# A change to a kernel

A Trainium2 kernel in raw Bass. Each change is traced through the code before it is run; then its result is given, and at the end why.

## The inputs

From the reference program:

~~~python
D_MODEL = 1024
BATCH = 1
SEQ = 256
DEPTH = 2
HEAD_DIM = 64
N_ATTN_HEADS = 8
N_KV_HEADS = 2
GQA_GROUP = N_ATTN_HEADS // N_KV_HEADS
ATTN_WIDTH = N_ATTN_HEADS * HEAD_DIM
KV_WIDTH = N_KV_HEADS * HEAD_DIM
ROPE_DIM = HEAD_DIM // 4
ROPE_THETA = 500000.0
DILATED_PATTERNS = ((128, 1), (512, 4), (2048, 16))
ATTN_BLOCK = 128
SSM_HEAD_DIM = 64
SSM_HEADS = 16
SSM_INNER = SSM_HEADS * SSM_HEAD_DIM
SSM_GROUPS = 2
D_STATE = 128
CONV_WIDTH = 4
CHUNK = 128
CONV_CH = SSM_INNER + 2 * SSM_GROUPS * D_STATE
MIX_WIDTH = ATTN_WIDTH + SSM_INNER
Q_END = ATTN_WIDTH
K_END = Q_END + KV_WIDTH
V_END = K_END + KV_WIDTH
Z_END = V_END + SSM_INNER
XBC_END = Z_END + CONV_CH
IN_PROJ = XBC_END + SSM_HEADS
FFN_HIDDEN = ((8 * D_MODEL + 3 * 256 - 1) // (3 * 256)) * 256
EPS = 1e-5
DEPTH_2 = 4
N_HEADS = D_MODEL // HEAD_DIM
D_FF = 2816
NORM_EPS = 1e-6
N_MIXERS = 3
REL_BUCKETS = 32
REL_MAX_DIST = 1024
QBLK = 128
A_KV_HEADS = 2
A_WINDOW = 128
B_KV_GROUPS = 4
CMP_LEN = 32
def setup_inputs(seed=0):
    out = dict(first_inputs(seed))
    for name, value in second_inputs(seed + 1).items():
        if name != "x":
            out[name + "_2"] = value
    return out
def setup_inputs(seed=0):
    import zlib
    import numpy as np
    out = dict(_drawn_inputs(seed))
    spreads = {}
    factors = {}
    for name, (base, spread) in spreads.items():
        noise = np.random.default_rng([zlib.crc32(name.encode()), seed]).standard_normal(out[name].shape)
        drawn = base * np.exp(spread * noise) if base else spread * noise
        out[name] = __import__('jax').numpy.asarray(drawn.astype(out[name].dtype))
    for name, factor in factors.items():
        out[name] = (out[name] * factor).astype(out[name].dtype)
    return out
~~~

## The kernel

This version passes the check below. Parts that the changes do not touch are left out, as marked.

~~~python
import math
from contextlib import ExitStack
import numpy as np
import concourse.bass as bass
from concourse import mybir
F32 = mybir.dt.float32
F32R = mybir.dt.float32r
I32 = mybir.dt.int32
ALU = mybir.AluOpType
ACT = mybir.ActivationFunctionType
AX_X = mybir.AxisListType.X
P = 128
SEQ = 256
NT = SEQ // P
D = 1024
KT = D // P
# ... lines 17 to 38 left out
NCMP = (SEQ - CMP_LEN) // CMP_STRIDE + 1
# ... lines 40 to 122 left out
def build_block(nc, T, out, stages):
    a = b = units = pairs = proj = gains = dups = outs = pre = post = 0
    for k, s in enumerate(stages):
        s.k = k
        s.a0, s.b0, s.unit0, s.pair0, s.proj0 = a, b, units, pairs, proj
        s.gain0, s.dup0, s.out0, s.pre, s.post = gains, dups, outs, pre, post
        outs += s.kind != "final"
        pre += s.kind != "final"
# ... lines 131 to 140 left out
            dups += DUPS[s.kind]
    A_TOTAL, B_TOTAL = a, b
    ctx = ExitStack()
    with ctx:
        def sb(name, shape, dt=F32):
            return ctx.enter_context(nc.sbuf_tensor(name, shape, dt))
        def sem(name):
# ... lines 148 to 154 stand in the diff
        raw_b = sb("raw_b", [P, 2, SLOT_B])
        hi_b, lo_b = sb("hi_b", [P, 2, SLOT_B], F32R), sb("lo_b", [P, 2, SLOT_B], F32R)
        h_hi, h_lo = sb("h_hi", [P, 2, SEQ], F32R), sb("h_lo", [P, 2, SEQ], F32R)
        const = sb("const", [P, KEPT_COLS])
        cols = sb("cols", [P, 4, P])
        small = sb("small", [P, SMALL])
        arena = sb("arena", [P, 18432])
# ... lines 162 to 172 left out
        def ar(at, width):
            assert at + width <= 18432
            return arena[:, at:at + width]
# ... lines 176 to 178 left out
        qT2 = ar(9216, 2048).rearrange("p (u t) -> p u t", u=8)
        kT2 = ar(11264, 2048).rearrange("p (u t) -> p u t", u=8)
        v2 = ar(13312, 2048).rearrange("p (t d) -> p t d", t=NT)
        probs = [ar(at, 768).rearrange("p (h c) -> p h c", h=2) for at in (15360, 16128, 6144)]
        probT = ar(16896, 1536).rearrange("p (b c) -> p b c", b=2)
        junk = ar(16896, 1024)
# ... lines 185 to 190 stand in the diff
        kcd = ar(16384, 128).rearrange("p (g h n) -> p g h n", g=BG, h=2)
        vcb = ar(14912, 256).rearrange("p (g d) -> p g d", g=BG)
        gates = ar(15168, 96).rearrange("p (t c) -> p t c", t=NT)
        craw = ar(15360, 1024).rearrange("p (m u t) -> p m u t", m=2, u=2)
        zsh = ar(16896, 4 * 272).rearrange("p (g t) -> p g t", g=BG)
        zpos = [ar(6144, 1024), ar(7168, 1024)]
# ... lines 197 to 204 left out
        conv = ar(8192, CT * SEQ).rearrange("p (c t) -> p c t", c=CT)
# ... lines 206 to 244 left out
        ones = sm(128)
        hid2, cmx, cden, gexp = shared[:, 0:128], shared[:, 128:160], shared[:, 160:192], shared[:, 192:288]
        rtab = sm(16)
        acc = ctx.enter_context(nc.psum_tensor("acc", [P, 4, 512], F32))
        gu = ctx.enter_context(nc.psum_tensor("gu", [P, 2, 512], F32))
        tp = ctx.enter_context(nc.psum_tensor("tp", [P, 2, 512], F32))
        accx = acc[:, :, :].rearrange("p (t h) n -> p t (h n)", t=NT)
        a_full = [sem("a_full0"), sem("a_full1")]
        b_full = [sem("b_full0"), sem("b_full1")]
        a_hi, a_lo, a_used = sem("a_hi"), sem("a_lo"), sem("a_used")
        b_hi, b_lo, b_used = sem("b_hi"), sem("b_lo"), sem("b_used")
        x_ready = [sem("x_ready0"), sem("x_ready1")]
        loaded, cols_ps, rows_ps = sem("loaded"), sem("cols_ps"), sem("rows_ps")
        angles, setup_dve, setup_act, bias_row_ready = sem("angles"), sem("setup_dve"), sem("setup_act"), sem("bias_row_ready")
        scratch_out, scratch_in = sem("scratch_out"), sem("scratch_in")
        out_done, post_sq = sem("out_done"), sem("post_sq")
# ... lines 261 to 267 stand in the diff
        score_ready, soft_ready, exp_ready, rden_ready, prob_ready = sem("score_ready"), sem("soft_ready"), sem("exp_ready"), sem("rden_ready"), sem("prob_ready")
        pt_ready, pt_whole, pt_act, pt_dve = sem("pt_ready"), sem("pt_whole"), sem("pt_act"), sem("pt_dve")
        o_ready, o_hi, o_lo = sem("o_ready"), sem("o_hi"), sem("o_lo")
        rope_pe, rope_dve = sem("rope_pe"), sem("rope_dve")
        tap3, conved, silued = sem("tap3"), sem("conved"), sem("silued")
        x_turned, xs_act, xs_dve, bc_half, bc_out = sem("x_turned"), sem("xs_act"), sem("xs_dve"), sem("bc_half"), sem("bc_out")
        dt_neg, dt_exp, dt_one, dt_log, dt_done = sem("dt_neg"), sem("dt_exp"), sem("dt_one"), sem("dt_log"), sem("dt_done")
        cs_ps, cs_out, decays, xdec_ready = sem("cs_ps"), sem("cs_out"), sem("decays"), sem("xdec_ready")
        row_ps, seg_ready, seg_exp, m_ready = sem("row_ps"), sem("seg_ready"), sem("seg_exp"), sem("m_ready")
        state_ps, state_out, ydiag_ps, yoff_ps = sem("state_ps"), sem("state_out"), sem("ydiag_ps"), sem("yoff_ps")
        skip_ready, y_ready = sem("skip_ready"), sem("y_ready")
        zsh_clear, zsh_full, w2_full = sem("zsh_clear"), sem("zsh_full"), sem("w2_full")
        z_ready, z_hi, z_lo = sem("z_ready"), sem("z_hi"), sem("z_lo")
        cmp_hid, hid_turned, hid_out, hid_rep = sem("cmp_hid"), sem("hid_turned"), sem("hid_out"), sem("hid_rep")
        cmp_kv, ckv_out = sem("cmp_kv"), sem("ckv_out")
        cmp_s, cmp_sub, cmp_exp, cmp_p = sem("cmp_s"), sem("cmp_sub"), sem("cmp_exp"), sem("cmp_p")
        cmp_pt, cmp_pt_out = sem("cmp_pt"), sem("cmp_pt_out")
        flip_ready, flip_act, final_sq = sem("flip_ready"), sem("flip_act"), sem("final_sq")
        stored = sem("stored")
# ... lines 287 to 328 left out
        def hi_slot_a(act, n, width=256, par=None):
            par = n % 2 if par is None else par
            act.wait_ge(a_full[par], fills(n, par, 32))
            if not isinstance(n, int) or n >= 2:
                act.wait_ge(a_used, n - 1)
            nc.scalar.activation(a_view(hi_a, par)[:, :, 0:width], a_view(raw_a, par)[:, :, 0:width],
                                 ACT.Copy).then_inc(a_hi, 1)
# ... lines 336 to 344 left out
        def hi_slot_b(act, m, par):
# ... lines 346 to 348 left out
            nc.scalar.activation(hi_b[:, par, :], raw_b[:, par, :], ACT.Copy).then_inc(b_hi, 1)
# ... lines 350 to 357 left out
        turn_bank = acc[:, :, :].rearrange("p (t h) (k c) -> p t h k c", t=NT, k=4)
        turn_others = [gu[:, 0, :], gu[:, 1, :], tp[:, 0, :], tp[:, 1, :]]
        def turn_y_pe(pe, L):
            for tt in range(NT):
                pe.wait_ge(yn_ready, 2 * L + tt + 1)
                for kt in range(KT):
# ... lines 364 to 367 left out
        def turn_y_act(act, L, col):
            for q in range(4):
                act.wait_ge(yturned, 4 * L + q + 1)
                for e in range(2):
                    kt = 2 * q + e
                    ins = nc.scalar.activation(oT_hi[:, 4 + kt, :], turn_others[q][:, e * 256:(e + 1) * 256],
                                               ACT.Copy, scale=col(kt))
# ... lines 375 to 403 left out
        def keep_warm(n):
            for _ in range(n):
                nc.tensor.matmul(tp[:, 0, 0:P], ident, C("flip"), start=True, stop=True)
# ... lines 407 to 415 left out
        def pre_act(act, s):
            col = pre_col(s)
            for t in range(NT):
                for h in range(2):
                    act.wait_ge(turned, 4 * s.pre + 2 * t + h + 1)
                    if t == 0 and h == 0 and s.k == 0:
                        wait_x(act, s, 0, 0)
                    for kt in range(4 * h, 4 * h + 4):
                        ins = nc.scalar.activation(xT_hi[:, kt, t * P:(t + 1) * P], turn_bank[:, t, h, kt % 4, :],
                                                   ACT.Copy, scale=col(kt))
                    ins.then_inc(turn_hi, 1)
                square_x(act, s, t)
            if s.k and stages[s.k - 1].kind in ("A", "C"):
                ahead_a(hi_slot_a, act, s.a0 + 1)
        def square_x(act, s, t):
            wait_x(act, s, t, 1)
            act.drain()
            nc.scalar.activation(junk, x[:, t, :], ACT.Square, scale=D ** -0.5, accum_out=ssx[:, t:t + 1]).then_inc(sq_act, 1)
        def by_t(v):
# ... lines 435 to 441 stand in the diff
                dve.wait_ge(turn_hi, 4 * s.pre + 2 + h + 1)
                for kt in range(4 * h, 4 * h + 4):
                    ins = nc.vector.scalar_tensor_tensor(by_t(xT_lo[:, kt, :]), turn_bank[:, :, h, kt % 4, :],
                                                         col(kt), by_t(xT_hi[:, kt, :].bitcast(F32)), ALU.mult, ALU.subtract)
                ins.then_inc(turn_lo, 1)
            dve.wait_ge(rstdx_ready, 2 * s.pre + 2)
            if s.kind == "B":
                nc.vector.tensor_scalar(nrstdx, rstdx, -1.0, None, ALU.mult)
            for t in range(NT):
                ins = nc.vector.tensor_scalar(diag[:, t, :], ident, rstdx[:, t:t + 1], None, ALU.mult)
            ins.then_inc(diag_ready, 1)
            if s.kind == "ffn":
                lo_slot_b(dve, s.b0, 0)
            ahead_a(lo_slot_a, dve, s.a0 + 1)
# ... lines 456 to 462 stand in the diff
        def wait_out(eng, s, t, c):
            if 2 * t + c < 3:
                eng.wait_ge(out_done, 3 * s.out0 + 2 * t + c + 1)
            elif s.kind == "ffn":
                eng.wait_ge(b_used, s.b0 + FT)
            else:
                eng.wait_ge(a_used, s.a0 + KINDS[s.kind][1])
        def post_act(act, s):
# ... lines 471 to 473 left out
            for t in range(NT):
                for c in range(2):
                    wait_out(act, s, t, c)
                    nc.scalar.activation(junk[:, c * 512:(c + 1) * 512], acc[:, 2 * t + c, :], ACT.Square, scale=scale,
                                         accum_out=ssy[:, 2 * t + c:2 * t + c + 1]).then_inc(post_sq, 1)
                act.drain()
        def post_dve(dve, s):
            def half(v, t, c):
                return v[:, t, c * 512:(c + 1) * 512]
            if not added_norm(s):
                for t in range(NT):
                    for c in range(2):
                        wait_out(dve, s, t, c)
                        if s.kind == "ffn":
                            ins = nc.vector.scalar_tensor_tensor(half(x, t, c), acc[:, 2 * t + c, :], rstdx[:, t:t + 1], half(x, t, c),
                                                                 ALU.mult, ALU.add)
                        else:
                            ins = nc.vector.tensor_tensor(half(x, t, c), acc[:, 2 * t + c, :], half(x, t, c), ALU.add)
# ... lines 492 to 495 left out
            for t in range(NT):
                dve.wait_ge(post_sq, e + 2 * t + 1)
                nc.vector.tensor_tensor(half(xn, t, 0), acc[:, 2 * t, :], gain_b[:, 0:512], ALU.mult)
                dve.wait_ge(post_sq, e + 2 * t + 2)
                nc.vector.tensor_tensor(half(xn, t, 1), acc[:, 2 * t + 1, :], gain_b[:, 512:1024], ALU.mult)
                dve.wait_ge(rstdy_ready, 2 * s.post + t + 1)
                dve.drain()
# ... lines 503 to 540 stand in the diff
                for c in range(2):
                    for i, (l, w) in enumerate(((lhs_hi, w_hi), (lhs_hi, w_lo), (lhs_lo, w_hi))):
                        mm = nc.tensor.matmul(acc[:, 2 * t + c, :], l[:, t * P:(t + 1) * P], w[:, c * 512:(c + 1) * 512],
                                              start=(start and i == 0), stop=(stop and i == 2))
                    if stop and 2 * t + c < 3:
                        mm.then_inc(out_done, 1)
            return mm
        def ffn_out_pe(pe, m, pm, start=False, stop=False):
            pe.wait_ge(hid_lo, m + 1)
            pe.wait_ge(b_lo, m + 1)
            down_pe(h_hi[:, pm, :], h_lo[:, pm, :], hi_b[:, pm, :], lo_b[:, pm, :], start, stop).then_inc(b_used, 1)
# ... lines 552 to 564 left out
        def ffn_last_pe(pe, s):
            def bank_pe(pm, t, c, stop):
                w = slice(c * 512, (c + 1) * 512)
                for i, (l, r) in enumerate(((h_hi, hi_b), (h_hi, lo_b), (h_lo, hi_b))):
                    mm = nc.tensor.matmul(acc[:, 2 * t + c, :], l[:, pm, t * P:(t + 1) * P], r[:, pm, w],
# ... lines 570 to 572 left out
            pe.wait_ge(hid_lo, m + 1)
            pe.wait_ge(b_lo, m + 1)
            for t, c in ((0, 0), (0, 1), (1, 0)):
                bank_pe(0, t, c, False)
            pe.wait_ge(hid_lo, m + 2)
            pe.wait_ge(b_lo, m + 2)
            for c in range(2):
                bank_pe(1, 0, c, True).then_inc(out_done, 1)
            bank_pe(0, 1, 1, False).then_inc(b_used, 1)
# ... lines 582 to 590 stand in the diff
                act.wait_ge(b_used, m - 1)
            nc.scalar.activation(h_hi[:, pm, :], hh32[:, pm, :], ACT.Copy).then_inc(hid_hi, 1)
            if more_a:
                hi_slot_a(act, n + 2, par=pa)
# ... lines 595 to 607 stand in the diff
            if more_a and more_b:
                lo_slot_a(dve, n + 2, par=pa)
            if more_b:
                lo_slot_b(dve, m + 1, 1 - pm)
        def ffn_tiles(eng, s, tile):
            def pair(i, more_a, end):
                for e in range(2):
# ... lines 615 to 625 left out
        def ffn_dve(dve, s):
            pre_dve(dve, s)
            dve.wait_ge(rb_ready, s.pre + 1)
            ffn_tiles(dve, s, ffn_tile_dve)
            post_dve(dve, s)
        def ffn_sync(sp, s):
# ... lines 632 to 639 left out
            def tile(n, m, j, pa, pm):
# ... lines 641 to 647 left out
                sp.dma_start(raw_b[:, pm, :], down[bass.ds(j * P, P), :]).then_inc(b_full[pm], 16)
# ... lines 649 to 676 left out
        def proj_pe(pe, s, i):
            n, p, mode, width = s.a0 + i, s.proj0 + i, proj_modes(s)[i], slot_words(s, i)
            bank = gu[:, p % 2, :]
            w_hi, w_lo = a_view(hi_a, n), a_view(lo_a, n)
            jobs = []
            if mode == "f":
                jobs = [("f", e * 256, e * P, P) for e in range(2)]
            elif mode == "m":
                jobs = [("f", 0, 0, P)] + [("t", 256 + t * P, P, P, t) for t in range(NT)]
            else:
                jobs = [("t", t * 256, 0, width, t) for t in range(NT)]
            pe.wait_ge(a_lo, n + 1)
# ... lines 689 to 695 stand in the diff
                for kt in range(KT):
                    wh, wl = w_hi[:, kt, c0:c0 + w], w_lo[:, kt, c0:c0 + w]
                    first, last = kt == 0, kt == KT - 1
                    if job[0] == "f":
                        o = bank[:, o0:o0 + 256]
                        nc.tensor.matmul(o, wh, xT_hi[:, kt, :], start=first, stop=False)
                        nc.tensor.matmul(o, wh, xT_lo[:, kt, :], start=False, stop=False)
                        mm = nc.tensor.matmul(o, wl, xT_hi[:, kt, :], start=False, stop=last)
                    else:
                        o, t = bank[:, o0:o0 + w], job[4]
                        xh, xl = xT_hi[:, kt, t * P:(t + 1) * P], xT_lo[:, kt, t * P:(t + 1) * P]
# ... lines 707 to 709 left out
            mm.then_inc(a_used, 1)
        def proj_done(eng, p):
            eng.wait_ge(proj_out[p % 2], p // 2 + 1)
        def evacuate(eng, s, i, copy):
            n, p = s.a0 + i, s.proj0 + i
            eng.wait_ge(a_used, n + 1)
            copy(gu[:, p % 2, :]).then_inc(proj_out[p % 2], 1)
        def scaled(out, bank, rows=slice(0, P)):
            n = out.shape[1]
            return nc.vector.tensor_tensor(out, bank.rearrange("p (u t) -> p u t", u=n),
                                           rb[rows, :].unsqueeze(1).broadcast_to([out.shape[0], n, SEQ]), ALU.mult)
        def by_token(out, bank, func=ACT.Copy, factor=None):
# ... lines 722 to 724 left out
        def out_pe(pe, s, slots):
            n_out = OUT_SLOTS[s.kind]
            first = s.a0 + KINDS[s.kind][1] - n_out
            for r in slots:
# ... lines 729 to 734 left out
                if r == n_out - 1:
                    last_out_pe(s, n, r).then_inc(a_used, 1)
# ... lines 737 to 741 left out
                mm.then_inc(a_used, 1)
        def last_out_pe(s, n, r):
            for t in range(NT):
                for c in range(2):
                    for e in range(2):
# ... lines 747 to 749 left out
                        w_hi, w_lo = hi_a[:, n % 2, w], lo_a[:, n % 2, w]
                        for i, (l, w) in enumerate(((l_hi, w_hi), (l_hi, w_lo), (l_lo, w_hi))):
                            mm = nc.tensor.matmul(acc[:, 2 * t + c, :], l, w, start=False, stop=(e == 1 and i == 2))
# ... lines 753 to 778 left out
        def scores_pe(pe, s, w):
# ... lines 780 to 784 left out
            for hh in range(2):
                r = slice(64 * hh, 64 * hh + 64)
                bank = acc[:, 2 * (g % 2) + hh, :]
# ... lines 788 to 790 left out
        def turn_probs_pe(pe, s, w):
# ... lines 792 to 795 left out
            for hh in range(2):
                for t in range(NT):
                    mm = nc.tensor.transpose(gu[:, 0, hh * 256 + t * P:hh * 256 + (t + 1) * P],
# ... lines 799 to 802 left out
            for hh in range(2):
                mm = nc.tensor.transpose(gu[:, 1, hh * P:(hh + 1) * P], probs[g % 3][:, hh, 256:384], ident)
            mm.then_inc(pt_ready, 1)
        def values_pe(pe, s, w):
# ... lines 807 to 814 left out
            for hh, c in ((0, c0), (1, c1)):
                r = slice(64 * hh, 64 * hh + 64)
                bank = tp[r, o % 2, :]
# ... lines 818 to 858 left out
        def attention_act(act, s, steps):
            W, nb = n_units(s), branches(s)
            for k in steps:
                if 0 <= k - 2 < W:
                    g = s.unit0 + k - 2
                    act.wait_ge(pt_ready, 2 * split_units(s, k - 2) - 1)
                    nc.scalar.activation(probT[:, g % 2, 0:512], gu[:, 0, :], ACT.Copy).then_inc(pt_act, 1)
# ... lines 866 to 879 left out
                if 0 <= k - 2 < W and (k - 2) % nb == nb - 1:
# ... lines 881 to 883 left out
                    nc.scalar.activation(oT_hi[:, u, :], tp[:, o % 2, 0:256], ACT.Copy).then_inc(o_hi, 1)
        def soft_dve(dve, s, k):
# ... lines 886 to 888 left out
            nc.vector.scalar_tensor_tensor(prob, acc[:, 2 * b:2 * b + 2, 0:384], HD ** -0.5, unit(s, k)[4],
                                           ALU.mult, ALU.add)
            dve.drain()
            soft_max_dve(dve, s, k)
        def soft_max_dve(dve, s, k):
            g = s.unit0 + k
            b, prob = g % 2, probs[g % 3]
            if s.kind == "A":
                nc.vector.tensor_tensor(prob[:, :, 128:256], prob[:, :, 128:256],
                                        C("window").unsqueeze(1).broadcast_to([P, 2, P]), ALU.add)
# ... lines 899 to 902 left out
            if s.kind == "A":
# ... lines 904 to 908 left out
                ins = nc.vector.tensor_tensor(sarg[:, b, :].rearrange("p (h t) -> p h t", h=2), n4, sk, ALU.add)
            ins.then_inc(soft_ready, 1)
        def rden_dve(dve, s, w):
# ... lines 912 to 914 left out
            if s.kind == "A":
                nc.vector.tensor_tensor(den[:, b, :], den[:, b, :], esink[:, b, :], ALU.add)
# ... lines 917 to 934 left out
        def attention_dve(dve, s, steps):
            W, nb = n_units(s), branches(s)
            for k in steps:
# ... lines 938 to 941 left out
                if 0 <= k - 2 < W:
                    g = s.unit0 + k - 2
                    dve.wait_ge(pt_ready, 2 * split_units(s, k - 2))
                    nc.vector.tensor_copy(probT[:, g % 2, 512:768], gu[:, 1, 0:256]).then_inc(pt_dve, 1)
                if 0 <= k - 3 < W and (k - 3) % nb == nb - 1:
# ... lines 947 to 949 left out
                    nc.vector.tensor_tensor(oT_lo[:, u, :], tp[:, o % 2, 0:256], oT_hi[:, u, :].bitcast(F32),
# ... lines 951 to 959 left out
        def half_keys(kt, c, bank):
            low, high = slice(0, 64), slice(64, 128)
            nc.vector.tensor_tensor(kt[low, c, :], bank[low, 0:256], rb[low, :], ALU.mult)
            return nc.vector.tensor_tensor(kt[high, c + 1, :], bank[high, 0:256], rb[high, :], ALU.mult)
# ... lines 964 to 990 left out
        turn_flat = tp[:, :, :].rearrange("p b c -> p (b c)")[:, 0:768]
        def score_banks(s, w):
            late = s.kind == "A" and w >= 5
            return (gu[:, 0, :], gu[:, 1, :]) if late else (acc[:, 2 * (w % 2), :], acc[:, 2 * (w % 2) + 1, :])
# ... lines 995 to 1019 left out
        def woven_turn_pe(pe, s, w):
# ... lines 1021 to 1026 left out
            for hh in range(2):
                for t in range(NT):
                    nc.tensor.transpose(tp[:, 0, hh * 256 + t * P:hh * 256 + (t + 1) * P],
                                        probs[g % 3][:, hh, t * P:(t + 1) * P], ident)
            for hh in range(2):
                mm = nc.tensor.transpose(tp[:, 1, hh * P:(hh + 1) * P], probs[g % 3][:, hh, 256:384], ident)
            mm.then_inc(pt_whole, 1)
        def woven_values_pe(pe, s, w):
# ... lines 1035 to 1038 left out
            for hh, c in ((0, c0), (1, c1)):
                bank = tp[slice(64 * hh, 64 * hh + 64), 1, :]
# ... lines 1041 to 1053 left out
        def woven_proj_pe(pe, s, i):
            n, p, mode = s.a0 + i, s.proj0 + i, proj_modes(s)[i]
            bank = gu[:, p % 2, :]
            w_hi, w_lo = a_view(hi_a, n), a_view(lo_a, n)
            pe.wait_ge(a_lo, n + 1)
            proj_done(pe, p - 2)
            for e in range(2):
                o, half = bank[:, e * 256:(e + 1) * 256], slice(e * P, (e + 1) * P)
                for kt in range(KT):
                    first, last = kt == 0, kt == KT - 1
                    if kt == KT // 2:
                        middle_pe(pe, s, 2 * i + e)
                    if mode == "f":
                        wh, wl = w_hi[:, kt, half], w_lo[:, kt, half]
                        nc.tensor.matmul(o, wh, xT_hi[:, kt, :], start=first, stop=False)
                        nc.tensor.matmul(o, wh, xT_lo[:, kt, :], start=False, stop=False)
                        mm = nc.tensor.matmul(o, wl, xT_hi[:, kt, :], start=False, stop=last)
                    else:
                        xh, xl = xT_hi[:, kt, half], xT_lo[:, kt, half]
                        nc.tensor.matmul(o, xh, w_hi[:, kt, :], start=first, stop=False)
                        nc.tensor.matmul(o, xh, w_lo[:, kt, :], start=False, stop=False)
                        mm = nc.tensor.matmul(o, xl, w_hi[:, kt, :], start=False, stop=last)
                if e == 1:
                    mm.then_inc(a_used, 1)
                end_pe(pe, s, 2 * i + e)
        def woven_out_pe(pe, s, r):
# ... lines 1080 to 1085 left out
            for e in range(2):
                k = 2 * r + e
                for t in range(NT):
                    if t:
                        middle_pe(pe, s, 2 * i + e)
                    for c in range(2):
                        w = slice(e * D + c * 512, e * D + (c + 1) * 512)
                        l_hi, l_lo = oT_hi[:, k, t * P:(t + 1) * P], oT_lo[:, k, t * P:(t + 1) * P]
                        w_hi, w_lo = hi_a[:, n % 2, w], lo_a[:, n % 2, w]
                        nc.tensor.matmul(acc[:, 2 * t + c, :], l_hi, w_hi, start=(k == 0), stop=False)
                        nc.tensor.matmul(acc[:, 2 * t + c, :], l_hi, w_lo, start=False, stop=False)
                        mm = nc.tensor.matmul(acc[:, 2 * t + c, :], l_lo, w_hi, start=False, stop=False)
                if e == 1:
                    mm.then_inc(a_used, 1)
# ... lines 1100 to 1135 left out
        def turned_act(act, s, w):
            g = s.unit0 + w
            act.wait_ge(pt_whole, woven_units(s, w))
            nc.scalar.activation(probT[:, g % 2, :], turn_flat, ACT.Copy).then_inc(pt_act, 1)
        def values_act(act, s, w):
            act.wait_ge(o_ready, s.pair0 + w + 1)
            nc.scalar.activation(oT_hi[:, w, :], tp[:, 1, 256:512], ACT.Copy).then_inc(o_hi, 1)
# ... lines 1143 to 1154 left out
        def ahead_act(act, s, i):
            act.wait_ge(a_used, s.a0 + i + 1)
            ahead_a(hi_slot_a, act, s.a0 + i + 2)
        def ac_dve(dve, s):
# ... lines 1159 to 1161 left out
            dve.wait_ge(rb_ready, s.pre + 1)
# ... lines 1163 to 1178 left out
        def values_dve(dve, s, w):
            dve.wait_ge(o_hi, s.pair0 + w + 1)
            nc.vector.tensor_tensor(oT_lo[:, w, :], tp[:, 1, 256:512], oT_hi[:, w, :].bitcast(F32),
                                    ALU.subtract).then_inc(o_lo, 1)
        def woven_soft_dve(dve, s, w):
# ... lines 1184 to 1186 left out
            scores = gu[:, :, 0:384] if late else acc[:, 2 * (w % 2):2 * (w % 2) + 2, 0:384]
            dve.wait_ge(score_ready, g + 1)
            nc.vector.scalar_tensor_tensor(prob, scores, HD ** -0.5, unit(s, w)[4], ALU.mult, ALU.add)
# ... lines 1190 to 1212 left out
        def b_pe(pe, s):
# ... lines 1214 to 1217 left out
            for m in range(2):
                pe.wait_ge(z_lo, m + 1)
                for q in range(2):
                    n = s.a0 + 11 + 2 * m + q
                    pe.wait_ge(a_lo, n + 1)
                    for kk in range(8):
# ... lines 1224 to 1227 left out
                        for l, w in ((xh, wh), (xh, wl), (xl, wh)):
                            mm = nc.tensor.matmul(tp[0:64, m, 0:256], l, w, start=(j == 0 and l is xh and w is wh),
                                                  stop=(j == CJ - 1 and l is xl))
                    mm.then_inc(a_used, 1)
            for m in range(2):
                pe.wait_ge(cmp_hid, m + 1)
                for e in range(2):
                    mm = nc.tensor.transpose(acc[:, m, 64 * e:64 * e + 64], hidt[0:64, m, e * P:(e + 1) * P], ident[0:64, 0:64])
# ... lines 1236 to 1238 left out
            for e in range(2):
                mm = nc.tensor.matmul(gu[:, 0, 0:64], w2dup[:, 0, e, :], hid2[:, 64 * e:64 * e + 64],
# ... lines 1241 to 1244 left out
            for g in range(BG):
                for e in range(2):
                    mm = nc.tensor.matmul(gu[:, 1, g * HD:(g + 1) * HD], hr[:, e, g, :], w2dup[:, 1, e, 0:HD],
# ... lines 1248 to 1250 left out
            for t in range(NT):
                for u in range(8):
                    c = 256 * t + 32 * u
                    mm = nc.tensor.matmul(gu[:, 0, c:c + 32], qT2[:, u, t * P:(t + 1) * P], kcd[:, u // 2, :, :],
# ... lines 1255 to 1259 left out
            for g in range(BG):
                for t in range(NT):
                    mm = nc.tensor.transpose(tp[:, g // 2, 256 * (g % 2) + t * P:256 * (g % 2) + (t + 1) * P],
# ... lines 1263 to 1268 left out
        def b_act(act, s):
            pre_act(act, s)
            rows_act(act, s)
            for i in range(11):
# ... lines 1273 to 1280 left out
                if i in (3, 5):
                    m = (i - 3) // 2
                    act.wait_ge(z_ready, m + 1)
                    nc.scalar.activation(oT_hi[:, 4 * m:4 * m + 4, :], zpos[m].rearrange("p (k t) -> p k t", k=4), ACT.Copy)\
# ... lines 1285 to 1290 left out
            for m in range(2):
                for q in range(2):
                    ahead_a(hi_slot_a, act, s.a0 + 11 + 2 * m + q + 2)
                act.wait_ge(a_used, s.a0 + 13 + 2 * m)
                nc.scalar.activation(hidt[0:64, m, :], tp[0:64, m, 0:256], ACT.Gelu_apprx_tanh).then_inc(cmp_hid, 1)
            act.wait_ge(hid_turned, 1)
            nc.scalar.activation(hid2, acc[:, 0, 0:P], ACT.Copy).then_inc(hid_out, 1)
            act.wait_ge(cmp_kv, 1)
            for h in range(2):
                r = slice(64 * h, 64 * h + 64)
                ins = nc.scalar.activation(kcd[r, :, h, :], gu[r, 0, 0:64].rearrange("p (g n) -> p g n", g=BG), ACT.Copy)
            ins.then_inc(ckv_out, 1)
            act.wait_ge(cmp_kv, 2)
            nc.scalar.activation(vcb, gu[:, 1, 0:256].rearrange("p (g n) -> p g n", g=BG), ACT.Copy).then_inc(ckv_out, 1)
# ... lines 1305 to 1307 left out
            for q in range(2):
                act.wait_ge(cmp_pt, q + 1)
                nc.scalar.activation(pcT[:, 2 * q:2 * q + 2, :], tp[:, q, :].rearrange("p (g t) -> p g t", g=2),
                                     ACT.Copy).then_inc(cmp_pt_out, 1)
# ... lines 1312 to 1314 left out
        def b_dve(dve, s):
            pre_dve(dve, s)
            nc.vector.memset(kcd, 0.0)
            dve.wait_ge(rb_ready, s.pre + 1)
            nc.vector.memset(zsh, 0.0).then_inc(zsh_clear, 1)
            for i in range(11):
# ... lines 1321 to 1323 left out
                if i in (2, 4):
# ... lines 1325 to 1327 left out
                    for g in range(BG):
                        src = zsh[:, g, :].rearrange("p (n c) -> p c n", c=CMP_STRIDE)
                        for half in range(2):
                            pos = cols[:, 1, 48 + 16 * m + 8 * half:48 + 16 * m + 8 * half + 8].unsqueeze(2).broadcast_to([P, 8, 16])
                            ins = nc.vector.tensor_tensor(z4[:, 8 * half:8 * half + 8, g, :], src[:, 0:16:2, half:half + 16],
                                                          pos, ALU.add)
# ... lines 1334 to 1345 left out
            nc.vector.tensor_scalar(gexp, gexp, 1.0, None, ALU.add)
# ... lines 1347 to 1350 left out
            for e in range(2):
                for g in range(BG):
                    c = 64 * e + 16 * g
                    ins = nc.vector.tensor_copy(hr[:, e, g, :, 0:16], acc[:, 1, c:c + 16].unsqueeze(1).broadcast_to([P, 4, 16]))
# ... lines 1355 to 1359 left out
            for t in range(NT):
                nc.vector.scalar_tensor_tensor(p4[:, t, :, 0:16], gu[:, 0, 256 * t:256 * t + 256].rearrange("p (h c) -> p h c", h=NH),
                                               HD ** -0.5, C("cmpbias")[:, 16 * t:16 * t + 16].unsqueeze(1).broadcast_to([P, NH, 16]),
                                               ALU.mult, ALU.add)
# ... lines 1364 to 1376 left out
            for t in range(NT):
                nc.vector.tensor_reduce(dn[:, t, :].unsqueeze(2), p4[:, t, :, 0:16], AX_X, ALU.add)
# ... lines 1379 to 1392 left out
        def hybrid_pe(pe, s):
            L = s.layer
            pre_pe(pe, s)
            for i in range(14):
# ... lines 1397 to 1400 left out
                for r, after in HY_ROPES.values():
                    if i == after:
# ... lines 1403 to 1406 left out
                        nc.tensor.matmul(tp[:, r % 2, 0:(512 if r else 256)], C("rot"), src,
# ... lines 1408 to 1415 left out
        def ssd_early_pe(pe, s):
            L = s.layer
            pe.wait_ge(silued, 6 * L + 6)
            for g in range(SSM_GROUPS):
                nc.tensor.transpose(tp[:, 0, g * P:(g + 1) * P], conv[:, 8 + g, 0:P], ident)
            for c in range(NT):
                for g in range(SSM_GROUPS):
                    nc.tensor.matmul(tp[:, 1, (2 * c + g) * P:(2 * c + g + 1) * P], conv[:, 8 + g, c * P:(c + 1) * P],
# ... lines 1424 to 1427 left out
            nc.tensor.matmul(tp[:, 0, 288:304], ones, da[:, 0:16], start=True, stop=True).then_inc(cs_ps, 1)
# ... lines 1429 to 1467 left out
        def hybrid_act(act, s):
# ... lines 1469 to 1502 left out
            nc.scalar.activation(btok, tp[:, 0, 0:256].rearrange("p (g n) -> p g n", g=2), ACT.Copy).then_inc(bc_half, 1)
            nc.scalar.activation(cbT, tp[:, 1, :].rearrange("p (c g l) -> p c g l", c=2, g=2), ACT.Copy).then_inc(bc_out, 1)
# ... lines 1505 to 1509 left out
            nc.scalar.activation(xs[:, 0, :], gu[:, :, :].rearrange("p g n -> p (g n)"), ACT.Copy).then_inc(xs_act, 1)
            for c in range(NT):
# ... lines 1512 to 1515 left out
                if c == 0:
                    act.wait_ge(state_ps, L + 1)
                    nc.scalar.activation(st0, gu[:, :, :].rearrange("p g n -> p (g n)"), ACT.Copy).then_inc(state_out, 1)
# ... lines 1519 to 1528 left out
        def hybrid_dve(dve, s):
# ... lines 1530 to 1569 left out
            def softplus():
# ... lines 1571 to 1577 left out
                nc.vector.tensor_scalar(dt_w, dt_u, 1.0, None, ALU.add).then_inc(dt_one, 1)
# ... lines 1579 to 1596 left out
            dve.wait_ge(rb_ready, s.pre + 1)
# ... lines 1598 to 1625 left out
            for c in range(NT):
# ... lines 1627 to 1634 left out
                if c == 0:
                    nc.vector.tensor_copy(xs[:, 1, :], tp[:, :, :].rearrange("p g n -> p (g n)")).then_inc(xs_dve, 1)
# ... lines 1637 to 1642 left out
            for c in range(NT):
                dve.wait_ge(skip_ready, 2 * L + c + 1)
                dve.wait_ge(ydiag_ps, 2 * L + c + 1)
                banks = tp if c == 0 else acc[:, 0:2, :]
# ... lines 1647 to 1669 left out
        def pre_pool(pool, s):
            for t in range(NT):
                pool.wait_ge(sq_act, 2 * s.pre + t + 1)
# ... lines 1673 to 1707 left out
        def final_act(act, s):
# ... lines 1709 to 1712 left out
            for b in range(4, 8):
                act.wait_ge(flip_ready, b + 1)
                flip_out(lambda o, i: nc.scalar.activation(o, i, ACT.Copy), b).then_inc(flip_act, 1)
# ... lines 1716 to 1745 left out
        def setup_pe(pe):
# ... lines 1747 to 1750 left out
            nc.tensor.matmul(tp[0:NH, 1, 0:384], rtab[0:NBUCKET, :], C("bucket", NBUCKET), start=True, stop=True).then_inc(rows_ps, 1)
        def setup_dve_(dve):
# ... lines 1753 to 1779 left out
            nc.vector.tensor_tensor(bias_row[0:NH, :], tp[0:NH, 1, 0:384], C("future", NH), ALU.add).then_inc(bias_row_ready, 1)
# ... lines 1781 to 1853 left out
~~~

## The check

Each version is built for the chip and then run in the instruction-level simulator with its race detector on. The run must end, and the outputs must be finite and agree with the reference within bounds. A version can fail by a data race, a semaphore race, a deadlock, NaN or inf, wrong values, a read of memory that it has not written, or a refusal by the build. The simulator fills memory that was never written with NaN and refuses most reads of bytes that still belong to an earlier tile.

## Change 1, to the kernel above

~~~diff
--- before.py
+++ after.py
@@ -148,7 +148,8 @@
             return ctx.enter_context(nc.semaphore(name))
         x = sb("x", [P, NT, D])
         rb = sb("rb", [P, SEQ])[:, :]
-        xT_hi, xT_lo = sb("xT_hi", [P, KT, SEQ], F32R), sb("xT_lo", [P, KT, SEQ], F32R)
+        xT = sb("xT", [P, 2, KT, SEQ], F32R)
+        xT_hi, xT_lo = xT[:, 0, :, :], xT[:, 1, :, :]
         oT_hi, oT_lo = sb("oT_hi", [P, 12, SEQ], F32R), sb("oT_lo", [P, 12, SEQ], F32R)
         raw_a = sb("raw_a", [P, 2, SLOT])
         hi_a, lo_a = sb("hi_a", [P, 2, SLOT], F32R), sb("lo_a", [P, 2, SLOT], F32R)
@@ -185,6 +186,7 @@
         diag = ar(17920, 256).rearrange("p (t c) -> p t c", t=NT)
         gs = ar(16384, 512).rearrange("p (b t) -> p b t", b=2)
         sg = ar(15360, 512).rearrange("p (b t) -> p b t", b=2)
+        parts = ar(13312, 1024).rearrange("p (b e t) -> p b e t", b=2, e=2)
         hh32 = ar(15872, 512).rearrange("p (b t) -> p b t", b=2)
         v2b = ar(13312, 1024).rearrange("p (t d) -> p t d", t=NT)
         w2dup = ar(14336, 512).rearrange("p (m e d) -> p m e d", m=2, e=2)
@@ -261,7 +263,7 @@
         sq_act, diag_ready, rb_ps, rb_ready, rstd_ready, rstdx_ready, rstdy_ready, rstdf_ready = sem("sq_act"), sem("diag_ready"), sem("rb_ps"), sem("rb_ready"), sem("rstd_ready"), sem("rstdx_ready"), sem("rstdy_ready"), sem("rstdf_ready")
         ssm_sq, yn_ready, yturned, yturn_hi, yturn_lo = sem("ssm_sq"), sem("yn_ready"), sem("yturned"), sem("yturn_hi"), sem("yturn_lo")
         turned, turn_hi, turn_lo = sem("turned"), sem("turn_hi"), sem("turn_lo")
-        hid_scaled, hid_gate, hid_ready, hid_hi, hid_lo = sem("hid_scaled"), sem("hid_gate"), sem("hid_ready"), sem("hid_hi"), sem("hid_lo")
+        hid_part, hid_scaled, hid_gate, hid_ready, hid_hi, hid_lo = sem("hid_part"), sem("hid_scaled"), sem("hid_gate"), sem("hid_ready"), sem("hid_hi"), sem("hid_lo")
         gain_full = sem("gain_full")
         proj_out = [sem("proj_out0"), sem("proj_out1")]
         k_dup = sem("k_dup")
@@ -435,7 +437,7 @@
             return v.rearrange("p (t c) -> p t c", t=NT)
         def rows_act(act, s):
             act.wait_ge(rb_ps, s.pre + 1)
-            nc.scalar.activation(rb, tp[:, 1, 0:256], ACT.Copy).then_inc(rb_ready, 1)
+            nc.scalar.activation(rb, acc[:, 0, 0:256], ACT.Copy).then_inc(rb_ready, 1)
         def pre_dve(dve, s):
             col = pre_col(s)
             for h in range(2):
@@ -456,7 +458,7 @@
         def rows_pe(pe, s):
             pe.wait_ge(diag_ready, s.pre + 1)
             for t in range(NT):
-                mm = nc.tensor.matmul(tp[:, 1, t * P:(t + 1) * P], ones, diag[:, t, :], start=True, stop=True)
+                mm = nc.tensor.matmul(acc[:, 0, t * P:(t + 1) * P], ones, diag[:, t, :], start=True, stop=True)
             mm.then_inc(rb_ps, 1)
         def added_norm(s):
             return not (s.kind == "hybrid" or (s.kind == "ffn" and s.block == 1))
@@ -503,38 +505,39 @@
                 for c in range(2):
                     nc.vector.scalar_tensor_tensor(half(x, t, c), half(xn, t, c), rstdy[:, t:t + 1], half(x, t, c),
                                                    ALU.mult, ALU.add).then_inc(x_ready[t], 1)
-        def first_products(pe, s, bank, w_hi, w_lo):
+        def first_products(pe, s, target, w_hi, w_lo):
             for part in range(3):
                 for q in range(2):
+                    if part != 1:
+                        pe.wait_ge((turn_hi, None, turn_lo)[part], (4 * s.pre + 2 + q + 1, None, 2 * s.pre + q + 1)[part])
                     if part == 2 and q == 1:
                         rows_pe(pe, s)
-                    if part != 1:
-                        pe.wait_ge((turn_hi, None, turn_lo)[part], (4 * s.pre + 2 + q + 1, None, 2 * s.pre + q + 1)[part])
                     for kt in range(4 * q, 4 * q + 4):
                         for e in range(2):
                             w = (w_lo if part == 1 else w_hi)[:, kt, e * P:(e + 1) * P]
-                            mm = nc.tensor.matmul(bank[:, e * 256:(e + 1) * 256], w, (xT_lo if part == 2 else xT_hi)[:, kt, :],
-                                                  start=(part == 0 and e == 0 and kt == 0), stop=(part == 2 and e == 1 and kt == KT - 1))
+                            o, opens, closes = target(e, part)
+                            mm = nc.tensor.matmul(o, w, (xT_lo if part == 2 else xT_hi)[:, kt, :],
+                                                  start=(opens and part == 0 and kt == 0), stop=(closes and part == 2 and kt == KT - 1))
             return mm
         def ffn_in_pe(pe, s, n, m, pa, pm, first=False):
             pe.wait_ge(a_hi, n + 1)
             if not isinstance(m, int) or m >= 2:
                 pe.wait_ge(hid_ready, m - 1)
             w_hi, w_lo = a_view(hi_a, pa), a_view(lo_a, pa)
+            banks = (gu, tp)[pm]
             if first:
                 pe.wait_ge(a_lo, n + 1)
-                first_products(pe, s, gu[:, pm, :], w_hi, w_lo).then_inc(a_used, 1)
+                first_products(pe, s, lambda e, part: (banks[:, e, (part // 2) * 256:(part // 2 + 1) * 256], True, True), w_hi, w_lo)\
+                    .then_inc(a_used, 1)
                 return
             for e in range(2):
-                o = gu[:, pm, e * 256:(e + 1) * 256]
                 for kt in range(KT):
-                    w = w_hi[:, kt, e * P:(e + 1) * P]
-                    nc.tensor.matmul(o, w, xT_hi[:, kt, :], start=(kt == 0), stop=False)
-                    nc.tensor.matmul(o, w, xT_lo[:, kt, :], start=False, stop=False)
+                    nc.tensor.matmul(banks[:, e, :], w_hi[:, kt, e * P:(e + 1) * P], xT[:, :, kt, :], start=(kt == 0), stop=False)
                 if e == 0:
                     pe.wait_ge(a_lo, n + 1)
                 for kt in range(KT):
-                    mm = nc.tensor.matmul(o, w_lo[:, kt, e * P:(e + 1) * P], xT_hi[:, kt, :], start=False, stop=(kt == KT - 1))
+                    mm = nc.tensor.matmul(banks[:, e, 0:256], w_lo[:, kt, e * P:(e + 1) * P], xT_hi[:, kt, :], start=False,
+                                          stop=(kt == KT - 1))
             mm.then_inc(a_used, 1)
         def down_pe(lhs_hi, lhs_lo, w_hi, w_lo, start, stop):
             for t in range(NT):
@@ -582,9 +585,11 @@
             bank_pe(1, 1, 0, True).then_inc(out_done, 1)
             bank_pe(1, 1, 1, True).then_inc(b_used, 1)
         def ffn_tile_act(act, n, m, pa, pm, more_a, more_b):
-            act.wait_ge(hid_scaled, m + 1)
+            act.wait_ge(a_used, n + 1)
             if not isinstance(m, int) or m >= 2:
                 act.wait_ge(hid_ready, m - 1)
+            nc.scalar.activation(parts[:, pm, :, :], (gu, tp)[pm][:, :, 256:512], ACT.Copy).then_inc(hid_part, 1)
+            act.wait_ge(hid_scaled, m + 1)
             nc.scalar.activation(sg[:, pm, :], gs[:, pm, :], ACT.Silu).then_inc(hid_gate, 1)
             act.wait_ge(hid_ready, m + 1)
             if not isinstance(m, int) or m >= 2:
@@ -595,13 +600,18 @@
             if more_b:
                 hi_slot_b(act, m + 1, 1 - pm)
         def ffn_tile_dve(dve, n, m, pa, pm, more_a, more_b):
-            dve.wait_ge(a_used, n + 1)
-            nc.vector.tensor_tensor(gs[:, pm, :], gu[:, pm, 0:256], rb, ALU.mult).then_inc(hid_scaled, 1)
+            banks = (gu, tp)[pm]
+            dve.wait_ge(hid_part, m + 1)
+            nc.vector.tensor_tensor(gs[:, pm, :], banks[:, 0, 0:256], parts[:, pm, 0, :], ALU.add)
+            dve.drain()
+            nc.vector.tensor_tensor(gs[:, pm, :], gs[:, pm, :], rb, ALU.mult).then_inc(hid_scaled, 1)
+            nc.vector.tensor_tensor(parts[:, pm, 1, :], banks[:, 1, 0:256], parts[:, pm, 1, :], ALU.add)
+            dve.drain()
             dve.wait_ge(hid_gate, m + 1)
             if not isinstance(m, int) or m >= 2:
                 dve.wait_ge(hid_lo, m - 1)
                 dve.wait_ge(hid_hi, m - 1)
-            nc.vector.tensor_tensor(hh32[:, pm, :], sg[:, pm, :], gu[:, pm, 256:512], ALU.mult).then_inc(hid_ready, 1)
+            nc.vector.tensor_tensor(hh32[:, pm, :], sg[:, pm, :], parts[:, pm, 1, :], ALU.mult).then_inc(hid_ready, 1)
             dve.wait_ge(hid_hi, m + 1)
             nc.vector.tensor_tensor(h_lo[:, pm, :], hh32[:, pm, :], h_hi[:, pm, :].bitcast(F32), ALU.subtract)\
                 .then_inc(hid_lo, 1)
@@ -689,7 +699,7 @@
             if p >= 2:
                 proj_done(pe, p - 2)
             if i == 0:
-                first_products(pe, s, bank, w_hi, w_lo).then_inc(a_used, 1)
+                first_products(pe, s, lambda e, part: (bank[:, e * 256:(e + 1) * 256], e == 0, e == 1), w_hi, w_lo).then_inc(a_used, 1)
                 return
             for job in jobs:
                 o0, c0, w = job[1:4]
~~~

### Trace

1. Hunks in order.
   - `xT` becomes one [P, 2, KT, SEQ] F32R tensor; `xT_hi` and `xT_lo` are views of it, with the same bytes in total.
   - `parts` is new at arena columns 13312 to 14336.
   - `hid_part` is a new semaphore.
   - `rows_act` and `rows_pe` move from tp bank 1 to `acc[:, 0, 0:256]`.
   - `first_products` takes `target(e, part)` and now waits on `turn_lo` before `rows_pe`.
   - `ffn_in_pe` uses both banks of gu (pm 0) or tp (pm 1), with a 512-column moving operand.
   - `ffn_tile_act` first copies columns 256:512 to `parts`.
   - `ffn_tile_dve` adds the halves, then scales and multiplies.
   - `proj_pe` passes a target into the single bank.

2. Are the views legal? `xT[:, 0, :, :]` is [P, 8, 256], so `xT_hi[:, kt, :]` and `.bitcast(F32)` keep their meaning. The moving `xT[:, :, kt, :]` is [P, 2, 256] with a step of 2048 elements between halves, inside the tensor's 4096-element row. The output `banks[:, e, :]` is 512 fp32, exactly one 2 KiB bank. The kernel already pairs a flat output with a 3-D moving operand: `gu[:, 0, c:c + 32]` with `kcd[:, u // 2, :, :]`.

3. Values in the ordinary tile. For e=0, eight matmuls put w_hi·x_hi in columns 0:256 and w_hi·x_lo in 256:512, with `start=(kt == 0)`. Eight more add w_lo·x_hi to 0:256. Those find their bits set, so they add. The halves sum to the old three products. For e=1 the start is in the other bank, so it clears nothing of e=0.

4. Values in the first tile. At kt=0, part 0, both e open, each in its own bank. Part 1 adds to 0:256. Part 2 writes 256:512 without a start. Is that garbage at kt=0? The Trainium skill's PSUM page says a first matmul clears the bits over the whole 2 KiB bank, and a later one overwrites where the bit is clear. So kt=0 of part 2 overwrites and kt=1 to 7 add. Nothing else starts in these banks meanwhile, because `rows_pe` now goes to acc.

5. `proj_pe` passes opens as `e == 0` and closes as `e == 1`, both in one bank. That gives the start at part 0, e 0, kt 0 and the stop at part 2, e 1, kt 7, exactly as in the removed line. e=1 at kt=0 finds cleared bits and overwrites.

6. Does `rows_pe` overwrite transposed x in acc bank 0? `turn_bank` is acc, with bank 0 holding t=0, h=0. ACT's reads carry `turn_hi`; part 0 waits up to `4 * s.pre + 4`, which covers all four groups. DVE reads banks 0 and 2 for h=0, and 1 and 3 for h=1. The moved wait at part 2, q 1 is `turn_lo` at `2 * s.pre + 2`, so both are finished, and `diag_ready` follows on the same DVE stream. `pre_dve` needs nothing from part 2, so there is no cycle.

7. Who writes acc bank 0 after the rows? In ffn it is the down product, behind `hid_lo`. `hid_lo` follows DVE's `rb_ready` wait, which follows ACT's read of acc. In B, transposes into `acc[:, m, ...]` wait `cmp_hid`, which ACT issues after `rows_act` and after later waits on PE. Scores into acc need q and k, and the printed feature-mode scaling reads `rb`. The full waits for hybrid and for A are among lines left out.

8. Bank reuse. Tile m=0 uses gu, m=1 tp, m=2 gu. PE at m=2 waits `hid_ready` ≥ 1. DVE raises that after tile 0's two adds, which themselves followed `hid_part` ≥ 1. Thus ACT's 256:512 read and both DVE 0:256 reads have finished. At m=3 it waits for 2, covering tp. A middle tile, m=10, waits for 9, which is tile 8; the last, 21 counted within the stage, follows the same rule on tp.

9. Bank conflicts. ACT reads both banks only after `a_used` ≥ n+1, carried by the tile's final matmul; PE completes matmuls in program order. DVE reads those banks only after `hid_part`, so ACT has left them. PE's next input tile is in the other pair. No two engines meet in one bank.

10. The wait `dve.wait_ge(a_used, n + 1)` is gone from DVE. ACT has it now, and `hid_part` passes it on. Later DVE work in the tile, including `lo_slot_a`, is still behind PE's completion.

11. SBUF hazards. ACT overwrites `parts[pm]` for tile m after `hid_ready` ≥ m-1, raised by the instruction that read `parts[:, pm, 1, :]` of tile m-2. DVE overwrites `gs[pm]` after it already waited `hid_gate` for tile m-2. The in-place add then multiply on gs has `dve.drain()` between, and so does the `parts[..., 1, ...]` add before its use. The removed early ordering of `sg` survives, since ACT still waits `hid_ready` ≥ m-1 ahead of the Silu.

12. Does `parts` overlap something live? sg is 15360 to 15872, hh32 to 16384, gs to 16896, junk to 17920, diag to 18176. `w2dup` begins at 14336, where `parts` ends. v2 and v2b share its bytes but belong to attention stages, whose values are consumed before the output products that make the ffn's x. The places of `xn` and `gain_b` are in lines left out.

13. Is tp free in ffn? Rows no longer touch it. Earlier attention readers of tp feed the output products, which precede x. `keep_warm` writes `tp[:, 0, 0:P]`, but its callers are left out; any call before tile 1 or after the last hidden tile would be harmless.

14. Deadlock check. ACT at tile 0 waits for `a_used` of tile 0, which needs slots prepared earlier. Previously ACT's `hid_scaled` wait implied the same event. DVE waits ACT's `hid_part`, and ACT then waits DVE's `hid_scaled`, in consistent order. `hid_part` rises once per tile and is awaited at m+1, like `hid_scaled`.

15. Operand rules. Each new DVE add has one PSUM and one SBUF input. ACT reads PSUM and writes SBUF fp32. All start at partition 0.

16. Weighing: no printed line yields a fault. The riskiest new access is PE's write to the whole gu or tp pair while two engines still read halves; `pe.wait_ge(hid_ready, m - 1)`, behind DVE's `hid_part` wait, closes it. What remains open is an unseen use of tp or of arena 13312. The forecast is a pass.

Verdict before the run: it passes the check (chance of passing: 83 in 100).

### Result

The version passed the check. It also gave the right result on a Trainium2 chip.

## Why change 1 passed

A near version failed with a data race:

~~~text
PsumBankConflict: PSUM bank conflict (core 0): PE WRITE(tp) and the earlier Activation READ(tp) both use PSUM bank 7, partitions 0-31, and nothing orders them: the earlier instruction is Activation instruction #146 and engine PE is only synchronized with Activation instructions through #145.
Prior Instruction I-1762 : ACT Activation wait:S[rb_ps]>=2 out=[dt.float32@rb_set:[[256, 128], [1, 256]]] in=[dt.float32@tp_set+512:[[1024, 128], [1, 256]], 0, 1, 0] func=ActivationFunctionType.Copy  update:S[rb_ready]++1
[cut]
~~~

From that version to this one:

~~~diff
--- before.py
+++ after.py
@@ -188,5 +188,4 @@
         sg = ar(15360, 512).rearrange("p (b t) -> p b t", b=2)
         parts = ar(13312, 1024).rearrange("p (b e t) -> p b e t", b=2, e=2)
-        gate_sum = ar(14336, 256)
         hh32 = ar(15872, 512).rearrange("p (b t) -> p b t", b=2)
         v2b = ar(13312, 1024).rearrange("p (t d) -> p t d", t=NT)
@@ -439,5 +438,5 @@
         def rows_act(act, s):
             act.wait_ge(rb_ps, s.pre + 1)
-            nc.scalar.activation(rb, tp[:, 1, 0:256], ACT.Copy).then_inc(rb_ready, 1)
+            nc.scalar.activation(rb, acc[:, 0, 0:256], ACT.Copy).then_inc(rb_ready, 1)
         def pre_dve(dve, s):
             col = pre_col(s)
@@ -460,5 +459,5 @@
             pe.wait_ge(diag_ready, s.pre + 1)
             for t in range(NT):
-                mm = nc.tensor.matmul(tp[:, 1, t * P:(t + 1) * P], ones, diag[:, t, :], start=True, stop=True)
+                mm = nc.tensor.matmul(acc[:, 0, t * P:(t + 1) * P], ones, diag[:, t, :], start=True, stop=True)
             mm.then_inc(rb_ps, 1)
         def added_norm(s):
@@ -510,8 +509,8 @@
             for part in range(3):
                 for q in range(2):
+                    if part != 1:
+                        pe.wait_ge((turn_hi, None, turn_lo)[part], (4 * s.pre + 2 + q + 1, None, 2 * s.pre + q + 1)[part])
                     if part == 2 and q == 1:
                         rows_pe(pe, s)
-                    if part != 1:
-                        pe.wait_ge((turn_hi, None, turn_lo)[part], (4 * s.pre + 2 + q + 1, None, 2 * s.pre + q + 1)[part])
                     for kt in range(4 * q, 4 * q + 4):
                         for e in range(2):
@@ -604,7 +603,7 @@
             banks = (gu, tp)[pm]
             dve.wait_ge(hid_part, m + 1)
-            nc.vector.tensor_tensor(gate_sum, banks[:, 0, 0:256], parts[:, pm, 0, :], ALU.add)
-            dve.drain()
-            nc.vector.tensor_tensor(gs[:, pm, :], gate_sum, rb, ALU.mult).then_inc(hid_scaled, 1)
+            nc.vector.tensor_tensor(gs[:, pm, :], banks[:, 0, 0:256], parts[:, pm, 0, :], ALU.add)
+            dve.drain()
+            nc.vector.tensor_tensor(gs[:, pm, :], gs[:, pm, :], rb, ALU.mult).then_inc(hid_scaled, 1)
             nc.vector.tensor_tensor(parts[:, pm, 1, :], banks[:, 1, 0:256], parts[:, pm, 1, :], ALU.add)
             dve.drain()
~~~

The easiest place to break is the second hidden tile's first write to bank 1 of tp, which is PSUM bank 7. `banks = (gu, tp)[pm]` sends tile 1 there, and the only bank-reuse wait, `pe.wait_ge(hid_ready, m - 1)`, concerns tile m-2. It says nothing about ACT's read of the broadcast rows.

The near version kept those rows in `tp[:, 1, 0:256]`. Its message names that read (ACT #146, `wait:S[rb_ps]>=2`, tp at offset 512) against a PE write of tp in bank 7, with PE synchronized only through #145. The PE write is likely tile 1's `banks[:, e, :]` at e=1; the message, cut as shown, prints only the ACT instruction.

Here `rows_act` reads `acc[:, 0, 0:256]` and `rows_pe` writes acc. In the ffn stage the next acc write is the down product, behind `pe.wait_ge(hid_lo, m + 1)`. DVE raises `hid_lo` only after `dve.wait_ge(rb_ready, s.pre + 1)`, so ACT's read is over.

The new place has earlier readers: the turned x in acc. `turn_hi` covers ACT, and the `turn_lo` wait, now ahead of `rows_pe`, covers DVE; `diag_ready` follows those DVE reads too.

The rule, from the message and the PSUM page: two engines' accesses to one bank and quadrant need an ordering.

The trace in hindsight. The forecast was right. Steps 6, 7 and 13 decided it: acc bank 0 is free when the rows arrive and stays theirs until read, and "Rows no longer touch it" clears tp.

Step 16 is true of the reuse it describes, but that is not where the near version broke: `hid_ready` ≥ m-1 orders tile m-2, not the rows' read before tile 1.

Step 4, "because rows_pe now goes to acc", is false: tile 0 uses gu, as step 8 says, and the old rows were in tp.

Step 13, "any call before tile 1 or after the last hidden tile would be harmless", is false: right after tile 21's last matmul, ACT and DVE still have to read tp.

Steps 7, 12 and 13 left hybrid, A, `xn`, `gain_b` and `keep_warm` open on left-out lines; the pass settles them for the tested run, in the simulator and on chip.

To carry over. When a PSUM pair becomes a double buffer, check each bank's first use as well as its reuse: find the wait that orders the previous tenant's reader, since a wait on tile m-2 does not cover a one-off reader such as the row broadcast.
